# A change to a kernel

A Trainium2 kernel in raw Bass. Each change is traced through the code before it is run; then its result is given, and at the end why.

## The inputs

From the reference program:

~~~python
D_MODEL = 1024
BATCH = 1
SEQ = 2048
DEPTH = 1
DEC_BATCH = 8
DEC_SEQ = 4
PAST_LEN = 16384
PAGE_SIZE = 128
ML_HEADS = 4
ML_DK = D_MODEL // 8
ML_DV = D_MODEL // 8
ML_WIDTH = ML_HEADS * ML_DV
ML_CHUNK = 64
GATE_SOFTCAP = 15.0
SWA_HEADS = 8
SWA_KV_HEADS = 2
SWA_HD = D_MODEL // 16
SWA_GROUP = SWA_HEADS // SWA_KV_HEADS
SWA_WIDTH = SWA_HEADS * SWA_HD
WINDOW = 128
REL_BUCKETS = 32
REL_MAX_DIST = 128
MIX_WIDTH = ML_WIDTH + SWA_WIDTH
D_FF = -(-8 * D_MODEL // (3 * 256)) * 256
ALPHA = (2.0 * DEPTH) ** 0.25
BETA = (8.0 * DEPTH) ** -0.25
LN_EPS = 1e-5
NORM_EPS = 1e-6
NEG_INF = -1e30
IN_SIZES = (ML_HEADS * ML_DK, ML_HEADS * ML_DK, ML_WIDTH, ML_WIDTH, ML_HEADS, ML_HEADS,
            SWA_WIDTH, SWA_KV_HEADS * SWA_HD, SWA_KV_HEADS * SWA_HD)
VALUE_COL_GROUPS = (2, 8)
IN_COLS = sum(IN_SIZES)
kernel_name = "hymba_mlstm_swa_sink_step"
_drawn_inputs = setup_inputs
def setup_inputs(seed: int = 0) -> dict:
    key = jax.random.key(seed)
    ks = jax.random.split(key, 20)
    f32 = jnp.float32
    def nrm(k, shape, s):
        return jax.random.normal(k, shape, f32) * s
    wb = min(WINDOW, PAST_LEN)
    col_scale = jnp.concatenate([jnp.full((n,), BETA if i in VALUE_COL_GROUPS else 1.0, f32)
                                 for i, n in enumerate(IN_SIZES)])
    return {
        "x_prompt": nrm(ks[0], (BATCH, SEQ, D_MODEL), 1.0),
        "x_sample": nrm(ks[1], (DEC_BATCH, DEC_SEQ, D_MODEL), 1.0),
        "state_mlstm_C": nrm(ks[2], (DEPTH, DEC_BATCH, ML_HEADS, ML_DK, ML_DV), 0.05),
        "state_mlstm_n": nrm(ks[3], (DEPTH, DEC_BATCH, ML_HEADS, ML_DK), 0.1),
        "state_mlstm_m": nrm(ks[4], (DEPTH, DEC_BATCH, ML_HEADS), 1.0),
        "cache_swa_k": nrm(ks[5], (DEPTH, DEC_BATCH, wb, SWA_KV_HEADS, SWA_HD), 1.0),
        "cache_swa_v": nrm(ks[6], (DEPTH, DEC_BATCH, wb, SWA_KV_HEADS, SWA_HD), BETA),
        "w_in": nrm(ks[7], (DEPTH, D_MODEL, IN_COLS), D_MODEL ** -0.5) * col_scale,
        "b_igate": nrm(ks[8], (DEPTH, ML_HEADS), 0.1),
        "b_fgate": jnp.linspace(3.0, 6.0, ML_HEADS, dtype=f32)[None] + nrm(ks[9], (DEPTH, ML_HEADS), 0.1),
        "ml_norm_g": 1.0 + nrm(ks[10], (DEPTH, ML_WIDTH), 0.02),
        "swa_sinks": nrm(ks[11], (DEPTH, SWA_HEADS), 0.5),
        "rel_bias": nrm(ks[12], (REL_BUCKETS, SWA_HEADS), 0.1),
        "w_out": nrm(ks[13], (DEPTH, MIX_WIDTH, D_MODEL), BETA * MIX_WIDTH ** -0.5),
        "ln1_g": 1.0 + nrm(ks[14], (DEPTH, D_MODEL), 0.02),
        "ln1_b": nrm(ks[15], (DEPTH, D_MODEL), 0.02),
        "w_ffn_in": nrm(ks[16], (DEPTH, D_MODEL, 2 * D_FF), BETA * D_MODEL ** -0.5),
        "w_ffn_out": nrm(ks[17], (DEPTH, D_FF, D_MODEL), BETA * D_FF ** -0.5),
        "ln2_g": 1.0 + nrm(ks[18], (DEPTH, D_MODEL), 0.02),
        "ln2_b": nrm(ks[19], (DEPTH, D_MODEL), 0.02),
    }
def setup_inputs(seed=0):
    import zlib
    import numpy as np
    out = dict(_drawn_inputs(seed))
    spreads = {}
    factors = {'ml_norm_g': 24.666,
     'swa_sinks': 200.0,
     'rel_bias': 110.453,
     'ln1_g': 7.837,
     'ln1_b': 7.769,
     'ln2_g': 24.083,
     'ln2_b': 23.638}
    for name, (base, spread) in spreads.items():
        noise = np.random.default_rng([zlib.crc32(name.encode()), seed]).standard_normal(out[name].shape)
        drawn = base * np.exp(spread * noise) if base else spread * noise
        out[name] = jnp.asarray(drawn.astype(out[name].dtype))
    for name, factor in factors.items():
        out[name] = (out[name] * factor).astype(out[name].dtype)
    return out
~~~

## The kernel

This version passes the check below. Parts that the changes do not touch are left out, as marked.

~~~python
from contextlib import ExitStack
import numpy as np
import concourse.bass as bass
from concourse import mybir
F32 = mybir.dt.float32
F32R = mybir.dt.float32r
ALU = mybir.AluOpType
ACT = mybir.ActivationFunctionType
AX = mybir.AxisListType
P = 128
D = 1024
KD = D // P
SEQ = 2048
DB, DT = 8, 4
NS = DB * DT
NT = SEQ + NS
NG = 5
TG = NT // NG
TOK = 104
NTT = TG // TOK
H = 4
C = 128
# ... lines 23 to 26 left out
FF = 2816
KF = FF // P
HALF = KF // 2
NPROJ = 22
MQ, MK, MV, MO, SQ, SK, SV = 0, 4, 8, 12, 16, 20, 21
QD, KD_SWA = H * P, 64
ML_SCALE = float(P) ** -0.5
SWA_SCALE = 64.0 ** -0.5
ALPHA = 2.0 ** 0.25
LN_EPS = 1e-5
NORM_EPS = 1e-6
CAP = 15.0
NEG = -1e30
HJ = 384
assert NG * TG == NT and NTT * TOK == TG
class Steps:
    def __init__(self, eng, sem, turn=0, each=0):
        self.eng, self.sem, self.turn, self.each, self.k = eng, sem, turn, each, 0
    def __call__(self, ins):
        self.k += 1
        ins.then_inc(self.sem, 1)
        self.eng.wait_ge(self.sem, self.turn * self.each + self.k)
    def end(self):
        assert self.k == self.each, (self.sem, self.k)
class Store:
    def __init__(self, nc, ctx):
        self.nc, self.ctx = nc, ctx
    def sb(self, name, shape, dt=F32):
        return self.ctx.enter_context(self.nc.sbuf_tensor(name, shape, dt))
    def ps(self, name, shape):
        return self.ctx.enter_context(self.nc.psum_tensor(name, shape, F32))
    def sem(self, name):
        return self.nc.alloc_semaphore(name)
# ... lines 60 to 76 stand in the diff
        g_zero = m.sem("p_g_zero")
        g_in = m.sem("p_g_in")
        g_hi = m.sem("p_g_hi")
        g_split = m.sem("p_g_split")
        raw_in = [m.sem(f"p_raw_in{s}") for s in range(2)]
        hi_done = [m.sem(f"p_hi{s}") for s in range(2)]
        lo_done = [m.sem(f"p_lo{s}") for s in range(2)]
        acc_full = m.sem("p_acc_full")
        acc_free = m.sem("p_acc_free")
# ... lines 86 to 112 stand in the diff
                    load(i, s)
                for s in range(2):
# ... lines 115 to 137 stand in the diff
                    act.wait_ge(g_in, 16)
# ... lines 139 to 147 stand in the diff
                    nc.gpsimd.tensor_tensor(wlo[:, s], raw[:, s], whi[:, s].bitcast(F32),
# ... lines 149 to 187 stand in the diff
                        n = s * NG + g
                        dve.wait_ge(acc_full, i * (2 * NG) + NG + n + 1)
                        nc.vector.tensor_copy(out[:, s, g * TG:(g + 1) * TG],
                                                     acc[(n + NG) % 2][:, 0:TG]).then_inc(acc_free, 1)
def gates(nc, io, keep):
    cols, bias, bias_prev, ident = keep["cols"], keep["bias"], keep["bias_prev"], keep["ident"]
    with ExitStack() as ctx:
        m = Store(nc, ctx)
        gi = m.sb("gi", [H, NT])
        gf = m.sb("gf", [H, NT])
        b = m.sb("b", [H, NT])
        run = m.sb("run", [H, NT])
        xs = m.sb("xs", [H, 2, NT])
        ue = m.sb("ue", [64, NT])
        start = m.sb("start", [H, SEQ])
        small = m.sb("small", [H, 32])
        m0 = m.sb("m0_sb", [H, DB])
        m_last = m.sb("m_last", [H, DB])
        mprev = m.sb("mprev", [H, NC])
        relb = m.sb("relb", [32, 8])
        onehot = m.sb("onehot", [32, HJ])
        outside = m.sb("outside", [8, HJ])
        ext = m.sb("ext_sb", [8, HJ])
        anti = m.sb("anti", [P, P])
        hank = m.sb("hank", [P, 8, 2 * W])
        srow = m.sb("srow", [32, 132])
        repl = m.sb("repl", [32, P])
        srow_all = m.sb("srow_all", [P, 132])
        smask = m.sb("smask", [P, 2, NS])
        ps = m.ps("ps", [P, 4, 512])
        pt = m.ps("pt", [P, 3, 512])
        loaded = m.sem("g_loaded")
        dve_s, act_s, pe_s, pool_s = m.sem("g_dve"), m.sem("g_act"), m.sem("g_pe"), m.sem("g_pool")
        stored = m.sem("g_stored")
        ext_out = m.sem("g_ext_out")
        ext_in = m.sem("g_ext_in")
# ... lines 224 to 227 left out
        def _(sp):
            for dst, src in ((relb[:], io["rel_bias"]), (onehot[:], io["c_onehot"]), (outside[:], io["c_outside"]),
                             (gi[:], io["gateT"][0:H]), (gf[:], io["gateT"][H:2 * H]),
# ... lines 231 to 237 left out
            sp.dma_start(hank[:], bass.AP(tensor=e, offset=0, ap=[[1, P], [HJ, 8], [1, 2 * W]])).then_inc(ext_in, 16)
            for g in range(2):
                for t in range(DT):
                    sp.dma_start(srow[g * 16 + t * J:g * 16 + t * J + J, :],
                                 bass.AP(tensor=e, offset=g * J * HJ + 127 - t, ap=[[HJ, J], [1, 132]])).then_inc(ext_in, 16)
            sp.wait_ge(act_s, SCALES)
            sp.dma_start(io["xsT"], xs[:]).then_inc(stored, 16)
# ... lines 245 to 255 left out
        def _(act):
# ... lines 257 to 266 left out
            a(nc.scalar.activation(xs[:, 1, 0:SEQ], xs[:, 1, 0:SEQ], ACT.Exp))
            a(nc.scalar.activation(xs[:, 1, SEQ:NT], xs[:, 1, SEQ:NT], ACT.Exp))
        @block.vector
        def _(dve):
# ... lines 271 to 273 left out
            v(nc.vector.tensor_copy(ext[:], ps[0:8, 0, 0:HJ]))
# ... lines 275 to 285 left out
            at = lambda r, t: r[:, SEQ + t:NT:DT]
# ... lines 287 to 295 left out
            v(nc.vector.tensor_tensor(xs[:, 0], b[:], run[:], ALU.subtract))
            v(nc.vector.tensor_copy(m_last[:], at(run, DT - 1)))
            v(nc.vector.tensor_copy(mprev[:, 1:NC], run[:, C - 1:SEQ - 1:C]))
            v(nc.vector.tensor_tensor(xs[:, 1, 0:SEQ].rearrange("h (c t) -> h c t", t=C),
                                      xs[:, 0, 0:SEQ].rearrange("h (c t) -> h c t", t=C),
                                      mprev[:].unsqueeze(2).broadcast_to([H, NC, C]), ALU.add))
            v(nc.vector.tensor_tensor(xs[:, 1, SEQ:NT].rearrange("h (c t) -> h c t", t=DT),
                                      xs[:, 0, SEQ:NT].rearrange("h (c t) -> h c t", t=DT),
                                      m0[:].unsqueeze(2).broadcast_to([H, DB, DT]), ALU.add))
            v(nc.vector.tensor_tensor(ue[0:H], gi[:], b[:], ALU.subtract))
# ... lines 306 to 312 left out
            for i in range(4):
                dve.wait_ge(pe_s, 5 + i)
                src = ps[:, i, :].rearrange("p (h k) -> p h k", k=2 * W)
# ... lines 316 to 322 left out
            for half in range(2):
                v(nc.vector.tensor_tensor(sb[:, half, P:].rearrange("p (b t) -> p b t", t=DT),
                                          smask[:, half].rearrange("p (b t) -> p b t", t=DT),
                                          srow_all[:, P:132].unsqueeze(1).broadcast_to([P, DB, DT]), ALU.add))
        @block.tensor
        def _(pe):
            q = lambda ins: ins.then_inc(pe_s, 1)
            pe.wait_ge(loaded, 16 * 11)
            q(pe.matmul(ps[0:8, 0, 0:HJ], relb[:], onehot[:], start=True, stop=True))
# ... lines 332 to 342 left out
            for i in range(4):
                q(pe.matmul(ps[:, i, :], anti[:], hank[:, 2 * i:2 * i + 2, :], start=True, stop=True))
            q(pe.matmul(pt[:, 0, 0:132], repl[:], srow[:], start=True, stop=True))
def prompt(nc, io, keep):
    cols, bias, bias_prev, ident = keep["cols"], keep["bias"], keep["bias_prev"], keep["ident"]
    with ExitStack() as ctx:
# ... lines 349 to 352 left out
        xs = m.sb("xs_b", [P, 2, H, 2, C])
# ... lines 354 to 384 left out
        m0, m3 = m.ps("m0b", [P, 512]), m.ps("m3b", [P, 512])
        m12 = m.ps("m12", [P, 2, 512])
        w01 = m.ps("w01", [P, 2, 512])
        w2, w3 = m.ps("w2b", [P, 512]), m.ps("w3b", [P, 512])
        heads_out = m12[:, :, 0:258].rearrange("p b (h e) -> p b h e", e=P + 1)
        const_in, zeroed, fence = m.sem("c_const"), m.sem("c_zeroed"), m.sem("c_fence")
        loaded = [m.sem(f"c_loaded{s}") for s in range(2)]
        names = ("k_turned v_turned scores sv_turned win out_ml state_up p_turned swa_out h_turned o_turned "
                 "e_ready qs_ready sv_ready nmx_ready p_ready kw_ready st_ready den_ready hn_ready ml_mixed "
                 "ow_ready msq_ready snk_arg sq_ready v_copied d_exp eo_ready p_exp pt_copied ssq_ready root_ready snk_exp "
                 "u_ready gate_sum gate_inv gate_ready bias_whole chunk_done").split()
        S = {n: m.sem("c_" + n) for n in names}
        each = dict.fromkeys(names, 1) | dict.fromkeys(("win", "p_turned", "nmx_ready", "p_exp", "pt_copied"), 4)
        dve_s = m.sem("c_dve")
        DVE_STEPS = 13
        AHEAD = 2
        mix_out = [m.sem(f"c_mix_out{s}") for s in range(2)]
        kv_out, st_out = m.sem("c_kv_out"), m.sem("c_st_out")
        def wait(eng, name, c, k=1):
            eng.wait_ge(S[name], c * each[name] + k + 1)
        block = ctx.enter_context(nc.Block())
        @block.sync
        def _(sp):
            def load(c, s):
                tok = bass.ds(c * C, C)
                sp.dma_start(inp[:, s], io["projT"][0:20, :, tok].rearrange("t p n -> p t n")).then_inc(loaded[s], 16)
                sp.dma_start(kwin[:, s], bass.AP(tensor=io["projT"].tensor, offset=SK * P * NT - W + c * C,
                                                 ap=[[NT, P], [1, 2 * W]])).then_inc(loaded[s], 16)
                sp.dma_start(svT[:, s], io["projT"][SV, :, tok]).then_inc(loaded[s], 16)
                sp.dma_start(xs[:, s].rearrange("p h w n -> p (h w) n"),
                             bass.AP(tensor=io["xsT"].tensor, offset=c * C, ap=[[0, P], [NT, 2 * H], [1, C]])).then_inc(loaded[s], 16)
            def store(c, s):
                sp.dma_start(io["mixT"][:, :, bass.ds(c * C, C)].rearrange("t p n -> p t n"), mix[:, s]).then_inc(mix_out[s], 16)
            for dst, src in ((causal[:], io["c_causal"]), (sinks[:], bass.AP(tensor=io["sinks"].tensor, offset=0, ap=[[0, P], [1, 8]])), (gml[:], io["g_ml"])):
                sp.dma_start(dst, src).then_inc(const_in, 16)
            for s in range(2):
                load(s, s)
            sp.dma_start(io["p_k"], io["projT"][SK, :, SEQ - W:SEQ]).then_inc(kv_out, 16)
            sp.dma_start(io["p_v"], io["projT"][SV, :, SEQ - W:SEQ]).then_inc(kv_out, 16)
            with sp.Fori(0, NC // 2 - 1) as i:
                for s in range(2):
# ... lines 426 to 428 left out
                    load(2 * i + 2 + s, s)
                    wait(sp, "chunk_done", 2 * i + s)
                    sp.wait_ge(const_in, 48)
                    store(2 * i + s, s)
            for s in range(2):
                wait(sp, "chunk_done", NC - 2 + s)
                store(NC - 2 + s, s)
# ... lines 436 to 443 left out
        def _(pool):
# ... lines 445 to 454 left out
            def chunk(i, s):
# ... lines 456 to 458 left out
                nc.gpsimd.tensor_tensor(expo[:], xs[:, s, :, 0], causal[:].unsqueeze(1).broadcast_to([P, H, C]),
                                        ALU.add).then_inc(S["e_ready"], 1)
                wait(pool, "out_ml", c, 0)
                nc.gpsimd.tensor_tensor(qs[:], inp[:, s, MQ:MQ + 4], xs[:, s, :, 1], ALU.mult).then_inc(S["qs_ready"], 1)
# ... lines 463 to 467 left out
            for s in range(2):
                chunk(0, s)
                if s == 0:
                    wait(pool, "nmx_ready", 0, 4)
                    nc.gpsimd.tensor_copy(bias[:, :, 0:W], bias_prev[:]).then_inc(S["bias_whole"], 1)
            with pool.Fori(1, NC // 2) as i:
# ... lines 474 to 476 left out
        def _(pe):
# ... lines 478 to 485 left out
            def turn_window(c, r, bank):
                wait(pe, "p_exp", c, r + 1)
                for g in range(2):
                    for half in range(2):
                        last = pe.transpose(bank[:, (2 * g + half) * W:(2 * g + half + 1) * W],
                                            pw[:, r % 2, g, half * W:half * W + W], ident[:])
                last.then_inc(S["p_turned"], 1)
            def window_values(c, s, r):
                wait(pe, "pt_copied", c, r + 1)
                for g in range(2):
                    for half in range(2):
                        last = pe.matmul(w3[:, r * P + g * 64:r * P + g * 64 + 64], ptw[:, r % 2, 2 * g + half],
                                         vs[:, s if half else 1 - s, g * 64:g * 64 + 64],
                                         start=(half == 0), stop=(half == 1))
# ... lines 500 to 504 left out
            def chunk(i, s, more):
# ... lines 506 to 540 left out
                if more:
# ... lines 542 to 547 left out
                if more:
# ... lines 549 to 562 left out
            with pe.Fori(0, NC // 2 - 1) as i:
# ... lines 564 to 568 left out
        def _(act):
# ... lines 570 to 576 left out
            def copy_turned(c, r):
                wait(act, "p_turned", c, r + 1)
                nc.scalar.activation(ptw[:, r % 2].rearrange("p a q -> p (a q)"), (m3 if r == 1 else w2)[:], ACT.Copy).then_inc(S["pt_copied"], 1)
            def scale_queries(s):
                nc.scalar.activation(sq8[:], inp[:, s, SQ:SQ + 4], ACT.Copy, scale=SWA_SCALE).then_inc(S["sq_ready"], 1)
            def chunk(i, s, more):
# ... lines 583 to 590 left out
                nc.scalar.activation(vaug[:, :, 0:P], m12[:, 0].rearrange("p (h e) -> p h e", e=P), ACT.Copy).then_inc(S["v_copied"], 1)
# ... lines 592 to 597 left out
                if more:
# ... lines 599 to 612 left out
                if more:
# ... lines 614 to 619 left out
            with act.Fori(0, NC // 2 - 1) as i:
# ... lines 621 to 625 left out
        def _(dve):
            def window_max(v, c, r, first=False):
                wait(dve, "win", c, 2 * (r // 2) + 2)
                if not first:
                    wait(dve, "p_exp", c, r - 1)
                dve.sem_inc(fence, 1)
                for g in range(2):
                    a, hd = 2 * r + g, g * J + r
                    last = nc.vector.tensor_tensor_reduce(
                        sw[:, r % 2, g], w01[:, g, (r % 2) * 256:(r % 2) * 256 + 256], bias[:, hd], 1.0,
                        sinks[:, a:a + 1], ALU.add, ALU.max, mx[:, a:a + 1])
                v(last)
                nc.vector.tensor_scalar(nmx[:, 2 * r:2 * r + 2], mx[:, 2 * r:2 * r + 2], -1.0, None,
                                        ALU.mult).then_inc(S["nmx_ready"], 1)
            def chunk(i, s, more):
# ... lines 641 to 643 left out
                emcol = cols[:, bass.ds(c, 1), 32:32 + H]
                sc_b = xs[:, s, :, 1]
                dve.wait_ge(loaded[s], i * 64 + 64)
                wait(dve, "d_exp", c, 0)
                nc.vector.tensor_copy(ucol[:, s].unsqueeze(1), cols[:, bass.ds(c, 1), 0:H]).then_inc(S["u_ready"], 1)
# ... lines 649 to 652 left out
                nc.vector.scalar_tensor_tensor(prob[:].rearrange("p h t -> p (h t)"), m12[:, 1], ML_SCALE,
                                               decay[:].rearrange("p h t -> p (h t)"), ALU.mult, ALU.mult).then_inc(S["p_ready"], 1)
                wait(dve, "k_turned", c)
                nc.vector.scalar_tensor_tensor(kw[:], m0[:].rearrange("p (h e) -> p h e", e=P), ML_SCALE,
                                               decay[:, :, C - 1:C].broadcast_to([P, H, P]), ALU.mult, ALU.mult).then_inc(S["kw_ready"], 1)
                window_max(v, c, 2)
                window_max(v, c, 3)
                wait(dve, "nmx_ready", c, 4)
                nc.vector.tensor_tensor(snk[:], sinks[:], nmx[:], ALU.add).then_inc(S["snk_arg"], 1)
                wait(dve, "gate_sum", c)
                nc.vector.reciprocal(gate[:], gate[:]).then_inc(S["gate_inv"], 1)
                wait(dve, "out_ml", c)
                nc.vector.tensor_copy(den[:].rearrange("p (b h) -> p b h", h=2).unsqueeze(3),
                                      heads_out[:, :, :, P:P + 1]).then_inc(S["den_ready"], 1)
                wait(dve, "state_up", c)
                for h in range(H):
                    last = nc.vector.scalar_tensor_tensor(state[:, h], state[:, h], sc_b[:, h, C - 1:C],
                                                          (m3, m0)[h // 2][:, (h % 2) * 129:(h % 2) * 129 + 129],
                                                          ALU.mult, ALU.add)
                last.then_inc(S["st_ready"], 1)
                wait(dve, "den_ready", c)
                v(nc.vector.scalar_tensor_tensor(rec[:], den[:], -1.0, den[:], ALU.mult, ALU.max))
                v(nc.vector.tensor_tensor(rec[:].unsqueeze(1), rec[:].unsqueeze(1), emcol, ALU.max))
                v(nc.vector.reciprocal(rec[:], rec[:]))
                wait(dve, "ssq_ready", c)
                v(nc.vector.tensor_tensor(root[:], ssq[:], rec[:], ALU.mult))
                v(nc.vector.tensor_tensor(root[:], root[:], rec[:], ALU.mult))
                nc.vector.tensor_scalar(root[:], root[:], 1.0 / P, NORM_EPS, ALU.mult, ALU.add).then_inc(S["msq_ready"], 1)
                wait(dve, "root_ready", c)
                v(nc.vector.reciprocal(root[:], root[:]))
                v(nc.vector.tensor_tensor(rec[:], rec[:], root[:], ALU.mult))
                nc.vector.tensor_tensor(hn[:].rearrange("p (b h) e -> p b h e", h=2), heads_out[:, :, :, 0:P],
                                        rec[:].rearrange("p (b h) -> p b h", h=2).unsqueeze(3).broadcast_to([P, 2, 2, P]),
# ... lines 686 to 700 stand in the diff
                nc.vector.tensor_tensor(mix[:, s, 0:4].rearrange("p h t -> p (h t)"), m3[:],
                                        gate[:].rearrange("p h t -> p (h t)"), ALU.mult).then_inc(S["ml_mixed"], 1)
# ... lines 703 to 708 stand in the diff
            dve.wait_ge(const_in, 48)
            dve.wait_ge(zeroed, 4)
            ahead = Steps(dve, dve_s)
            window_max(ahead, 0, 0, True)
            window_max(ahead, 0, 1, True)
            with dve.Fori(0, NC // 2 - 1) as i:
                for s in range(2):
                    chunk(i, s, True)
            for s in range(2):
                chunk(NC // 2 - 1, s, s == 0)
            dve.wait_ge(S["st_ready"], NC + 1)
            nc.vector.tensor_copy(nlast[:].unsqueeze(2), state[:, :, P:P + 1]).then_inc(dve_s, 1)
def sample(nc, io, keep):
    cols, ident, sbias = keep["cols"], keep["ident"], keep["sbias"]
    with ExitStack() as ctx:
        m = Store(nc, ctx)
        inp = m.sb("s_inp", [P, NPROJ, NS])
        xs = m.sb("s_xs", [P, H, 2, NS])
        state = m.sb("s_state", [P, DB * H, P + 1])
        n0 = m.sb("s_n0", [P, DB * H])
        kc = m.sb("s_kc", [P, DB, W])
        vc = m.sb("s_vc", [P, DB, P])
        causal = m.sb("s_causal", [NS, NS])
        sinkcol = m.sb("s_sinkcol", [P, 1])
        gml = m.sb("s_gml", [P, H])
        expo = m.sb("s_expo", [NS, H, NS])
        decay = m.sb("s_decay", [NS, H, NS])
        prob = m.sb("s_prob", [NS, H, NS])
        vaug = m.sb("s_vaug", [NS, H, P + 1])
        ktok = m.sb("s_ktok", [NS, H, P])
        kw = m.sb("s_kw", [NS, DB, H, P])
        qs = m.sb("s_qs", [P, H, DB * (NS + DT)])
# ... lines 741 to 751 left out
        kv = m.ps("s_kv", [P, 2, 512])
        upd = m.ps("s_upd", [P, 2, 512])
        ho = m.ps("s_ho", [P, 2, 512])
        sc = m.ps("s_sc", [P, 512])
        wi = m.ps("s_wi", [P, 512])
        heads_out = ho[0:NS, :, 0:258].rearrange("p b (h e) -> p b h e", e=P + 1)
        names = "loaded zeroed v_done a_done kv_turned scores win p_turned win_out heads up h_turned stored".split()
        S = {n: m.sem("s_" + n) for n in names}
        LOADS = 12
        block = ctx.enter_context(nc.Block())
        sig = {n: m.sem("s_v_" + n) for n in ("expo", "prob", "kw", "nmx", "snk", "wprob", "pt", "den", "msq", "hn", "state", "mixed", "tok", "qb", "qs")}
        @block.sync
        def _(sp):
            tok = slice(SEQ, NT)
            for dst, src in (
                    (inp[:], io["projT"][:, :, tok].rearrange("t p n -> p t n")),
                    (xs[:].rearrange("p h w n -> p (h w) n"),
                     bass.AP(tensor=io["xsT"].tensor, offset=SEQ, ap=[[0, P], [NT, 2 * H], [1, NS]])),
# ... lines 770 to 776 left out
            for i, a in enumerate("kv"):
# ... lines 778 to 790 left out
        def _(pe):
            pe.wait_ge(S["loaded"], 16 * LOADS)
            for i, a in enumerate((SK, SV)):
# ... lines 794 to 802 left out
            for b in range(DB):
                half, rows = b // 4, slice(32 * (b % 4), 32 * (b % 4) + 32)
                q = qb[:, b].rearrange("p g t j -> p (g t j)")
                pe.matmul(wi[rows, half * 160:half * 160 + W], q, kc[:, b], start=True, stop=True)
                last = pe.matmul(wi[rows, half * 160 + W:half * 160 + 160], q, inp[:, SK], start=True, stop=True)
# ... lines 808 to 817 left out
            for half in range(2):
                pe.transpose(wi[:, half * P:half * P + P], swin[:, half, 0:W], ident[:])
                last = pe.transpose(wi[0:NS, 256 + half * P:256 + half * P + P], swin[:, half, W:W + NS], ident[:])
# ... lines 821 to 830 left out
            for b in range(DB):
                half, c = b // 4, slice(32 * (b % 4), 32 * (b % 4) + 32)
                pe.matmul(sc[:, b * 32:b * 32 + 32], vc[:, b], pt1[:, half, c], start=True, stop=False)
                last = pe.matmul(sc[:, b * 32:b * 32 + 32], kvtok[:, 1], pt2[:, half, c], start=False, stop=True)
# ... lines 835 to 840 left out
        def _(act):
# ... lines 842 to 847 left out
            for half in range(2):
                a(nc.scalar.activation(swin[:, half], swin[:, half], ACT.Exp, bias=nmx[:, half:half + 1],
                                       accum_out=psums[:, half:half + 1]))
# ... lines 851 to 858 left out
        def _(dve):
# ... lines 860 to 867 left out
            for h in range(H):
                last = nc.vector.scalar_tensor_tensor(expo[:, h], xs[0:NS, h, 0], cols[0:NS, NC, h:h + 1], causal[:],
                                                      ALU.add, ALU.add)
            last.then_inc(sig["expo"], 1)
            for h in range(H):
                last = nc.vector.tensor_tensor(
                    qs[:, h].rearrange("p (b r) -> p b r", r=NS + DT)[:, :, 0:DT],
                    inp[:, MQ + h].rearrange("p (b t) -> p b t", t=DT), xs[:, h, 1].rearrange("p (b t) -> p b t", t=DT), ALU.mult)
# ... lines 876 to 899 left out
            for half in range(2):
                last = nc.vector.tensor_scalar(swin[:, half], swin[:, half], snk[:, half:half + 1], None, ALU.mult)
# ... lines 902 to 922 left out
            for b in range(DB):
                dve.wait_ge(S["up"], b + 1)
                for h in range(H):
                    last = nc.vector.scalar_tensor_tensor(
                        state[:, b * H + h], state[:, b * H + h], xs[:, h, 1, DT * b + DT - 1:DT * b + DT],
# ... lines 928 to 940 left out
def layer(nc, io):
    OUT1, IN, OUT2 = 8, 2 * KF, 16
    FIRST = OUT1 + IN
# ... lines 944 to 946 left out
    BANKS = 4
    NORMS = 2 * NTT
    with ExitStack() as ctx:
        m = Store(nc, ctx)
        raw = m.sb("l_raw", [P, 2, HALF, P])
        whi = m.sb("l_whi", [P, 2, HALF, P], F32R)
        wlo = m.sb("l_wlo", [P, 2, HALF, P], F32R)
        ah = m.sb("ah", [P, KD, TG], F32R)
        al = m.sb("al", [P, KD, TG], F32R)
        mixr = m.sb("mixr", [P, KD, TG])
        nxt = m.sb("nxt", [P, KD, TG])
        res = m.sb("res", [P, KD, TG])
        hh = m.sb("hh", [P, KF, TG], F32R)
        hl = m.sb("hl", [P, KF, TG], F32R)
        hbuf = m.sb("hbuf", [P, TG])
        silu = m.sb("silu", [P, 2, TG])
# ... lines 963 to 965 left out
        gb1 = m.sb("gb1", [P, 2, KD])
# ... lines 967 to 970 left out
        acc = m.ps("l_acc", [P, BANKS, 512])
        turned = m.ps("turned", [P, 2, 512])
        back = m.ps("back", [P, 2, 512])
        S = {n: m.sem("l_" + n) for n in
             "const_in mix_in x_in hi_done lo_done slab_done evac mix_split ta_full tb_full normed root_arg root_done "
             "x1_split silu_done h_hi h_split mix_hi y_ready moved".split()}
        raw_in = [m.sem(f"l_raw_in{s}") for s in range(2)]
        y_out = [m.sem(f"l_y_out{s}") for s in range(2)]
        dve_s = m.sem("l_dve")
        fences = m.sem("l_fences")
# ... lines 981 to 986 left out
        def _(sp):
            def slab8(i, s):
                sp.dma_start(raw[:, s, 0:KD], io["wB"][bass.ds(i, 1)].rearrange("a p k n -> (a p) k n")).then_inc(raw_in[s], 16)
            def slab11(i, s):
                sp.dma_start(raw[:, s], io["w2"][bass.ds(i, 1)].rearrange("a p k n -> (a p) k n")).then_inc(raw_in[s], 16)
            def stream(base, lo, hi, load, off):
                with sp.Fori(lo, hi) as u:
                    for s in range(2):
                        sp.wait_ge(S["lo_done"], base + 2 * u + s - 1)
                        apart(sp)
                        load(2 * u + s + off, s)
            def mixed(g):
                sp.dma_start(mixr[:], io["mixT"][:, :, bass.ds(g * TG, TG)].rearrange("t p n -> p t n")).then_inc(S["mix_in"], 16)
            def tokens(g):
                sp.dma_start(nxt[:], io["xT"][bass.ds(g, 1)].rearrange("a p k n -> (a p) k n")).then_inc(S["x_in"], 16)
# ... lines 1002 to 1005 left out
            row = lambda a: bass.AP(tensor=io[a].tensor, offset=0, ap=[[0, TOK], [1, D]])
# ... lines 1007 to 1009 left out
            with sp.Fori(0, NG - 1) as g:
                at = g * SLABS + FIRST
# ... lines 1012 to 1021 left out
            stream((NG - 1) * SLABS + FIRST, 0, 8, slab11, 0)
        @block.gpsimd
        def _(pool):
            def rest(base, lo, hi, k):
                with pool.Fori(lo, hi) as u:
                    for s in range(2):
                        pool.wait_ge(S["hi_done"], base + 2 * u + s + 1)
                        nc.gpsimd.tensor_tensor(wlo[:, s, 0:k], raw[:, s, 0:k], whi[:, s, 0:k].bitcast(F32), ALU.subtract).then_inc(S["lo_done"], 1)
            rest(0, 0, FIRST // 2, KD)
            with pool.Fori(0, NG - 1) as g:
                at = g * SLABS + FIRST
                rest(at, 0, HEAD, HALF)
                rest(at + 2 * HEAD, 0, OUT1 // 2, KD)
                rest(at + OUT1, HEAD, 8, HALF)
                rest(at + OUT1 + OUT2, 0, KF, KD)
            rest((NG - 1) * SLABS + FIRST, 0, 8, HALF)
        @block.scalar
        def _(act):
            def rounded(n, k):
                for s in range(2):
                    act.wait_ge(raw_in[s], n // 2 * 16 + 16 if isinstance(n, int) else n * 8 + 16)
                    act.wait_ge(S["slab_done"], n + s + 1)
                    act.wait_ge(S["const_in"], CONSTS)
                    nc.scalar.activation(whi[:, s, 0:k], raw[:, s, 0:k], ACT.Copy).then_inc(S["hi_done"], 1)
# ... lines 1046 to 1049 left out
            def store(g, i):
                act.wait_ge(S["y_ready"], g * NTT + i + 1)
                act.dma_start(io["y"][bass.ds(g * TG + i * TOK, TOK), :], nrm[:, i % 2]).then_inc(y_out[i % 2], 16)
            def gated(g, base, j, s):
# ... lines 1054 to 1056 left out
                nc.scalar.activation(silu[:, s], acc[:, 2 * s, 0:TG], ACT.Silu).then_inc(S["silu_done"], 1)
            def pairs(g, base, lo, hi, last):
                with act.Fori(lo // 2, hi // 2 - last) as q:
                    for s in range(2):
                        rounded(base + 4 * q + 2 * s + 2, KD)
                        gated(g, base, 2 * q + s, s)
                if last:
                    rounded(base + 2 * hi - 2, KD)
                    gated(g, base, hi - 2, 0)
                    rounded(base + 2 * hi, HALF)
                    gated(g, base, hi - 1, 1)
            for s in range(2):
                act.sem_inc(y_out[s], 16)
            for s in range(2):
                act.wait_ge(raw_in[s], 16)
                nc.scalar.activation(whi[:, s, 0:KD], raw[:, s, 0:KD], ACT.Copy).then_inc(S["hi_done"], 1)
            with act.Fori(1, 5) as u:
                rounded(u * 2, KD)
# ... lines 1075 to 1077 left out
            with act.Fori(0, NG - 1) as g:
                at = g * SLABS + FIRST
                norm = g * NORMS + NTT
                rounded(at + 2, HALF)
                rounded(at + 4, KD)
                with act.Fori(1, OUT1 // 2) as u:
                    rounded(at + 4 + 2 * u, KD)
                rounded(at + OUT1 + 2 * HEAD, HALF)
                for t in range(HEAD, 8):
                    rounded(at + OUT1 + 2 * t + 2, HALF if t < 7 else KD)
                    if t < HEAD + NTT:
                        root(norm + t - HEAD)
                for i in range(NTT):
                    rounded(at + OUT1 + OUT2 + 2 * i + 2, KD)
                    gated(g + 1, at + OUT1 + OUT2, i, i % 2)
                    root(norm + NTT + i)
                    store(g, i)
                pairs(g + 1, at + OUT1 + OUT2, NTT, KF, 1)
            at = (NG - 1) * SLABS + FIRST
            with act.Fori(1, 8) as u:
                rounded(at + 2 * u, HALF)
            for i in range(NTT):
                root((NG - 1) * NORMS + NTT + i)
                store(NG - 1, i)
            for s in range(2):
                act.wait_ge(y_out[s], 16 + 16 * NG * NTT // 2)
        @block.tensor
        def _(pe):
            def slab(n, s, bank, hx, lx, k0, k, total):
                pe.wait_ge(S["lo_done"], n + 1)
                for c in range(k):
                    a = k0 + c
                    pe.matmul(acc[:, bank, 0:TG], whi[:, s, c], hx[:, a], start=(a == 0), stop=False)
                    pe.matmul(acc[:, bank, 0:TG], whi[:, s, c], lx[:, a], start=False, stop=False)
                    last = pe.matmul(acc[:, bank, 0:TG], wlo[:, s, c], hx[:, a], start=False, stop=(a == total - 1))
                last.then_inc(S["slab_done"], 1)
            def tile(n, m, b):
                pe.wait_ge(S["evac"], m + 1)
                slab(n, b % 2, b, ah, al, 0, KD, KD)
# ... lines 1117 to 1120 left out
            def turn(src, i):
                for k in range(KD):
# ... lines 1123 to 1125 left out
            def turn_back(g, i):
                pe.wait_ge(S["x1_split"], g * NTT + i + 1)
                for k in range(KD):
# ... lines 1129 to 1134 left out
            with pe.Fori(0, OUT1 // BANKS) as q:
# ... lines 1136 to 1145 left out
            with pe.Fori(0, IN // BANKS) as q:
                for b in range(BANKS):
                    tile(q * BANKS + b + OUT1, q * BANKS + b + OUT1, b)
            with pe.Fori(0, NG - 1) as g:
                at = g * SLABS + FIRST
                ta = g * TILES + FIRST
# ... lines 1152 to 1179 left out
                with pe.Fori(NTT // 2, KF // 2) as q:
                    for b in range(BANKS):
                        tile(ai + q * BANKS + b, ti + q * BANKS + b, b)
            at, ta = (NG - 1) * SLABS + FIRST, (NG - 1) * TILES + FIRST
            pe.wait_ge(S["h_split"], NG * KF + 2)
            with pe.Fori(0, 2) as q:
# ... lines 1186 to 1188 left out
            for i in range(NTT):
                pe.wait_ge(S["normed"], (NG - 1) * NORMS + NTT + i)
                turn(res, i)
        @block.vector
        def _(dve):
# ... lines 1194 to 1196 left out
            def split_mix(turn):
                nc.vector.tensor_copy(ah[:], mixr[:]).then_inc(S["mix_hi"], 1)
                dve.wait_ge(S["mix_hi"], turn + 1)
                nc.vector.tensor_tensor(al[:], mixr[:], ah[:].bitcast(F32), ALU.subtract).then_inc(S["mix_split"], 1)
            def add(dst, t, bank, slab):
                dve.wait_ge(S["slab_done"], slab + 3)
                nc.vector.scalar_tensor_tensor(dst[:, t], dst[:, t], ALPHA, acc[:, bank, 0:TG], ALU.mult, ALU.add).then_inc(S["evac"], 1)
            def normed(v, n, g, i, second):
# ... lines 1205 to 1214 left out
                nc.vector.tensor_scalar(nrm[:, i % 2], turned_tok, mv[:, 0:1], rstd[:, 1:2],
                                        ALU.subtract, ALU.mult).then_inc(S["normed"], 1)
            def split(v, g, i):
# ... lines 1218 to 1224 left out
                v(nc.vector.tensor_tensor(nxt[:, :, t], nxt[:, :, t], gb1[:, 1].unsqueeze(2).broadcast_to([P, KD, TOK]), ALU.add))
                v(nc.vector.tensor_copy(ah[:, :, t], nxt[:, :, t]))
                nc.vector.tensor_tensor(al[:, :, t], nxt[:, :, t], ah[:, :, t].bitcast(F32), ALU.subtract).then_inc(S["x1_split"], 1)
# ... lines 1228 to 1231 left out
            def gated(g, base, tiles, j, s):
# ... lines 1233 to 1235 left out
                nc.vector.tensor_tensor(hbuf[:], silu[:, s], acc[:, 2 * s + 1, 0:TG], ALU.mult).then_inc(S["evac"], 2)
                dve.wait_ge(S["evac"], tiles + 2 * j + 2 + BANKS)
                at = bass.ds(j, 1)
                nc.vector.tensor_copy(hh[:, at], hbuf[:].unsqueeze(1)).then_inc(S["h_hi"], 1)
                dve.wait_ge(S["h_hi"], g * KF + j + 1)
                nc.vector.tensor_tensor(hl[:, at], hbuf[:].unsqueeze(1), hh[:, at].bitcast(F32), ALU.subtract).then_inc(S["h_split"], 1)
# ... lines 1242 to 1244 left out
            dve.wait_ge(S["x_in"], 16)
# ... lines 1246 to 1255 left out
            with dve.Fori(0, KF // 2) as q:
# ... lines 1257 to 1259 left out
            with dve.Fori(0, NG - 1) as g:
                at = g * SLABS + FIRST
                ta = g * TILES + FIRST
# ... lines 1263 to 1270 left out
                dve.wait_ge(S["x_in"], g * 16 + 32)
# ... lines 1272 to 1287 left out
                with dve.Fori(NTT // 2, KF // 2) as q:
# ... lines 1289 to 1291 left out
            at = (NG - 1) * SLABS + FIRST
            for t in range(8):
                add(res, t, t % BANKS, at + 2 * t + 1)
            v = Steps(dve, dve_s, NG - 1, v.each)
            v.k = before
            for i in range(NTT):
                normed(v, (NG - 1) * NORMS + NTT + i, NG - 1, i, True)
                output(v, (NG - 1) * NORMS + NTT + i, i)
def bass_hymba_step(nc, io):
    io["projT"] = nc.dram_tensor("projT", [NPROJ, P, NT], F32, kind="Internal").ap()
    io["gateT"] = nc.dram_tensor("gateT", [8, NT], F32, kind="Internal").ap()
    io["xsT"] = nc.dram_tensor("xsT", [H, 2, NT], F32, kind="Internal").ap()
    io["ext"] = nc.dram_tensor("ext", [8, HJ], F32, kind="Internal").ap()
    io["mixT"] = nc.dram_tensor("mixT", [8, P, NT], F32, kind="Internal").ap()
    project(nc, io)
    with ExitStack() as ctx:
        m = Store(nc, ctx)
        keep = {
# ... lines 1310 to 1314 left out
            "ident_in": m.sem("ident_in"),
# ... lines 1316 to 1325 left out
def constants():
# ... lines 1327 to 1335 left out
    smask = np.stack([np.where(half * 4 + row[:, None] // 32 == seq, 0.0, NEG) for half in range(2)], 1)
    s, t = np.arange(C)[:, None], np.arange(C)
    ds, dt = np.arange(NS)[:, None], np.arange(NS)
    return {
# ... lines 1340 to 1344 left out
        "c_causal_s": np.where((ds <= dt) & (ds // DT == dt // DT), 0.0, NEG),
# ... lines 1346 to 1350 left out
def layout(a):
# ... lines 1352 to 1356 left out
    out = {
        "xT": np.ascontiguousarray(x.reshape(NG, TG, KD, P).transpose(0, 3, 2, 1)),
        "wA": slabs(w[:, cols], KD),
        "wG": np.ascontiguousarray(w[:, gates].reshape(KD, P, 8).transpose(1, 0, 2)),
    }
    swa = [512 + (g * J + j) * 64 + d for j in range(J) for g in range(2) for d in range(64)]
    w1 = slabs(f("w_ffn_in")[0], KD)
    out.update({
        "wB": np.concatenate([slabs(f("w_out")[0][[*range(512), *swa]], KD), w1.reshape(2, KF, P, KD, P).swapaxes(0, 1).reshape(2 * KF, P, KD, P)]),
        "w2": f("w_ffn_out")[0].reshape(2, HALF, P, KD, P).transpose(3, 0, 2, 1, 4).reshape(2 * KD, P, HALF, P),
        "g1": f("ln1_g").reshape(KD, P).T, "b1": f("ln1_b").reshape(KD, P).T, "g2": f("ln2_g"), "b2": f("ln2_b"),
# ... lines 1368 to 1386 left out
OUTS = {
    "y": [NT, D],
# ... lines 1389 to 1391 left out
def kernel(**inputs):
# ... lines 1393 to 1396 left out
    io = {n: nc.dram_tensor("in_" + n, a.shape, F32, kind="ExternalInput").ap() for n, a in arrays.items()}
# ... lines 1398 to 1403 left out
    return (
        one(o["y"][0:SEQ]), np.ascontiguousarray(o["y"][SEQ:NT]).reshape(DB, DT, D),
# ... lines 1406 to 1409 left out
~~~

## The check

Each version is built for the chip and then run in the instruction-level simulator with its race detector on. The run must end, and the outputs must be finite and agree with the reference within bounds. A version can fail by a data race, a semaphore race, a deadlock, NaN or inf, wrong values, a read of memory that it has not written, or a refusal by the build. The simulator fills memory that was never written with NaN and refuses most reads of bytes that still belong to an earlier tile. The race detector takes semaphore waits and drains, with what follows from them, as order. Queue order serves between TensorE's matmuls and transposes, except in the row-tile case below; on another engine it does not order a compute instruction's write after an earlier compute instruction's read, whatever the distance. It also counts as data races, when nothing orders them, two engines on one PSUM bank and 32-partition quadrant, reads included; two matmuls from different row tiles of one tiling mode into one bank and quadrant; and two Pool instructions in which different Q7 cores both read or both write the same 16 partitions, the cores being counted from each operand's start partition. A wait on an engine's compute instruction covers its earlier compute instructions. Most reads of SBUF or PSUM bytes last written under another tensor's name are refused, padding included.

## Change 1, to the kernel above

~~~diff
--- before.py
+++ after.py
@@ -60,17 +60,19 @@
 def project(nc, io):
     with ExitStack() as ctx:
         m = Store(nc, ctx)
+        XK, XR = KD // 2, 3
         xh = m.sb("xh", [P, KD, NT], F32R)
         xl = m.sb("xl", [P, KD, NT], F32R)
-        xraw = m.sb("xraw", [P, KD, TG])
+        xraw = m.sb("xraw", [P, XR, XK, TG])
+        graw = m.sb("graw", [P, KD, P])
         raw = m.sb("raw", [P, 2, KD, P])
         whi = m.sb("whi", [P, 2, KD, P], F32R)
         wlo = m.sb("wlo", [P, 2, KD, P], F32R)
         ghi = m.sb("ghi", [P, KD, P], F32R)
         glo = m.sb("glo", [P, KD, P], F32R)
         out = m.sb("out", [P, 2, NT])
-        grow = m.sb("grow", [8, NT])
-        acc = [m.ps(f"acc{i}", [P, 512]) for i in range(2)]
+        grow = m.sb("grow", [8, 2, TG])
+        acc = [m.ps(f"acc{i}", [P, 512]) for i in range(8)]
         x_in = m.sem("p_x_in")
         x_hi = m.sem("p_x_hi")
         x_split = m.sem("p_x_split")
@@ -86,27 +88,44 @@
         out_free = [m.sem(f"p_out_free{s}") for s in range(2)]
         g_stored = m.sem("p_g_stored")
         ITER = NPROJ // 2
+        FIRST = 3 * NG
         block = ctx.enter_context(nc.Block())
+        def half(t, h):
+            return t[:, h % 2 * XK:h % 2 * XK + XK, h // 2 * TG:h // 2 * TG + TG]
         @block.sync
         def _(sp):
             def load(i, s):
                 sp.dma_start(raw[:, s], io["wA"][bass.ds(i * 2 + s, 1)].rearrange("a p k n -> (a p) k n")).then_inc(raw_in[s], 16)
-            def store(i, s):
-                sp.wait_ge(acc_free, (i * 2 + s + 2) * NG)
+            def load_x(h):
+                sp.dma_start(xraw[:, h % XR], io["xT"][h // 2, :, h % 2 * XK:h % 2 * XK + XK]).then_inc(x_in, 16)
+            def store(i, s, tiles=None):
+                sp.wait_ge(acc_free, tiles or (i * 2 + s + 2) * NG)
                 sp.wait_ge(g_in, 16)
                 sp.dma_start(io["projT"][bass.ds(i * 2 + s, 1)].rearrange("a p n -> (a p) n"),
                              out[:, s]).then_inc(out_free[s], 16)
+            def store_gates(g):
+                sp.wait_ge(acc_free, 3 * g + 1)
+                sp.dma_start(io["gateT"][:, g * TG:g * TG + TG], grow[:, g % 2]).then_inc(g_stored, 16)
+            load_x(0)
             sp.wait_ge(g_zero, 1)
-            sp.dma_start(raw[:, 0, :, 0:8], io["wG"]).then_inc(g_in, 16)
-            sp.dma_start(xraw[:], io["xT"][0]).then_inc(x_in, 16)
-            sp.wait_ge(g_split, 1)
+            sp.dma_start(graw[:, :, 0:8], io["wG"]).then_inc(g_in, 16)
+            load_x(1)
             for s in range(2):
                 load(0, s)
-            with sp.Fori(1, NG) as g:
-                sp.wait_ge(x_split, g)
-                sp.wait_ge(g_in, 16)
-                sp.dma_start(xraw[:], io["xT"][bass.ds(g, 1)].rearrange("a p k n -> (a p) k n")).then_inc(x_in, 16)
-            with sp.Fori(1, ITER) as i:
+            load_x(2)
+            for h in range(XR, 2 * NG):
+                sp.wait_ge(x_split, h - XR + 1)
+                load_x(h)
+                if h >= 5 and h % 2:
+                    store_gates((h - 5) // 2)
+            for s in range(2):
+                sp.wait_ge(lo_done[s], 1)
+                load(1, s)
+            for g in range(NG - 2, NG):
+                store_gates(g)
+            for s in range(2):
+                store(0, s, FIRST)
+            with sp.Fori(2, ITER) as i:
                 for s in range(2):
                     sp.wait_ge(lo_done[s], i)
                     sp.wait_ge(g_in, 16)
@@ -115,23 +134,28 @@
                     store(i - 1, s)
             for s in range(2):
                 store(ITER - 1, s)
-            sp.wait_ge(acc_free, NG)
-            sp.dma_start(io["gateT"], grow[:]).then_inc(g_stored, 16)
-            sp.wait_ge(g_stored, 16)
+            sp.wait_ge(g_stored, 16 * NG)
             for s in range(2):
                 sp.wait_ge(out_free[s], 16 * (ITER + 1))
         @block.scalar
         def _(act):
+            def round_x(h):
+                act.wait_ge(x_in, h * 16 + 16)
+                nc.scalar.activation(half(xh, h), xraw[:, h % XR], ACT.Copy).then_inc(x_hi, 1)
+            round_x(0)
             act.wait_ge(g_in, 16)
-            nc.scalar.activation(ghi[:], raw[:, 0], ACT.Copy).then_inc(g_hi, 1)
-            with act.Fori(0, NG) as g:
-                act.wait_ge(x_in, g * 16 + 16)
-                act.wait_ge(g_in, 16)
-                nc.scalar.activation(xh[:, :, bass.ds(g * TG, TG)], xraw[:], ACT.Copy).then_inc(x_hi, 1)
+            nc.scalar.activation(ghi[:], graw[:], ACT.Copy).then_inc(g_hi, 1)
+            round_x(1)
             for s in range(2):
                 act.wait_ge(raw_in[s], 16)
                 nc.scalar.activation(whi[:, s], raw[:, s], ACT.Copy).then_inc(hi_done[s], 1)
-            with act.Fori(1, ITER) as i:
+            for h in range(2, 2 * NG):
+                round_x(h)
+            for s in range(2):
+                act.wait_ge(raw_in[s], 32)
+                act.wait_ge(acc_full, FIRST - 1 + s)
+                nc.scalar.activation(whi[:, s], raw[:, s], ACT.Copy).then_inc(hi_done[s], 1)
+            with act.Fori(2, ITER) as i:
                 for s in range(2):
                     act.wait_ge(raw_in[s], i * 16 + 16)
                     act.wait_ge(acc_full, (i * 2 + s) * NG)
@@ -139,9 +163,9 @@
                     nc.scalar.activation(whi[:, s], raw[:, s], ACT.Copy).then_inc(hi_done[s], 1)
         @block.gpsimd
         def _(pool):
-            nc.gpsimd.memset(raw[:, 0], 0.0).then_inc(g_zero, 1)
+            nc.gpsimd.memset(graw[:], 0.0).then_inc(g_zero, 1)
             pool.wait_ge(g_hi, 1)
-            nc.gpsimd.tensor_tensor(glo[:], raw[:, 0], ghi[:].bitcast(F32), ALU.subtract).then_inc(g_split, 1)
+            nc.gpsimd.tensor_tensor(glo[:], graw[:], ghi[:].bitcast(F32), ALU.subtract).then_inc(g_split, 1)
             with pool.Fori(0, ITER) as i:
                 for s in range(2):
                     pool.wait_ge(hi_done[s], i + 1)
@@ -149,39 +173,55 @@
                                             ALU.subtract).then_inc(lo_done[s], 1)
         @block.tensor
         def _(pe):
-            def product(bank, hi, lo, g):
+            def product(bank, hi, lo, g, halves=False):
                 for k in range(KD):
+                    if halves and k % XK == 0:
+                        pe.wait_ge(x_split, 2 * g + k // XK + 1)
                     xs = slice(g * TG, (g + 1) * TG)
                     pe.matmul(acc[bank][:, 0:TG], hi[:, k], xh[:, k, xs], start=(k == 0), stop=False)
                     pe.matmul(acc[bank][:, 0:TG], hi[:, k], xl[:, k, xs], start=False, stop=False)
                     last = pe.matmul(acc[bank][:, 0:TG], lo[:, k], xh[:, k, xs], start=False, stop=(k == KD - 1))
-                return last
+                last.then_inc(acc_full, 1)
             pe.wait_ge(g_split, 1)
             for g in range(NG):
-                pe.wait_ge(x_split, g + 1)
-                if g >= 2:
-                    pe.wait_ge(acc_free, g - 1)
-                product(g % 2, ghi, glo, g).then_inc(acc_full, 1)
-            with pe.Fori(0, ITER) as i:
+                for j, (hi, lo) in enumerate(((ghi, glo), *((whi[:, s], wlo[:, s]) for s in range(2)))):
+                    t = 3 * g + j
+                    if g == 0 and j:
+                        pe.wait_ge(lo_done[j - 1], 1)
+                    if t >= 6:
+                        pe.wait_ge(acc_free, t - 5)
+                    product(2 + t % 6, hi, lo, g, halves=(j == 0))
+            with pe.Fori(1, ITER) as i:
                 for s in range(2):
                     pe.wait_ge(lo_done[s], i + 1)
                     for g in range(NG):
                         n = s * NG + g
                         pe.wait_ge(acc_free, i * (2 * NG) + NG + n - 1)
-                        product((n + NG) % 2, whi[:, s], wlo[:, s], g).then_inc(acc_full, 1)
+                        product((n + NG) % 2, whi[:, s], wlo[:, s], g)
         @block.vector
         def _(dve):
+            def split_x(h):
+                dve.wait_ge(x_hi, h + 1)
+                nc.vector.tensor_tensor(half(xl, h), xraw[:, h % XR], half(xh, h).bitcast(F32),
+                                        ALU.subtract).then_inc(x_split, 1)
             for s in range(2):
                 dve.sem_inc(out_free[s], 16)
-            with dve.Fori(0, NG) as g:
-                dve.wait_ge(x_hi, g + 1)
-                xs = bass.ds(g * TG, TG)
-                nc.vector.tensor_tensor(xl[:, :, xs], xraw[:], xh[:, :, xs].bitcast(F32),
-                                        ALU.subtract).then_inc(x_split, 1)
+            split_x(0)
+            split_x(1)
             for g in range(NG):
-                dve.wait_ge(acc_full, g + 1)
-                nc.vector.tensor_copy(grow[:, g * TG:(g + 1) * TG], acc[g % 2][0:8, 0:TG]).then_inc(acc_free, 1)
-            with dve.Fori(0, ITER) as i:
+                if g < NG - 1:
+                    split_x(2 * g + 2)
+                    split_x(2 * g + 3)
+                for j in range(3):
+                    t = 3 * g + j
+                    if j == 0 and g >= 2:
+                        dve.wait_ge(g_stored, 16 * (g - 1))
+                    dve.wait_ge(acc_full, t + 1)
+                    if j == 0:
+                        nc.vector.tensor_copy(grow[:, g % 2], acc[2 + t % 6][0:8, 0:TG]).then_inc(acc_free, 1)
+                    else:
+                        nc.vector.tensor_copy(out[:, j - 1, g * TG:(g + 1) * TG], acc[2 + t % 6][:, 0:TG]).then_inc(acc_free, 1)
+            with dve.Fori(1, ITER) as i:
                 for s in range(2):
                     dve.wait_ge(out_free[s], i * 16 + 16)
                     for g in range(NG):
@@ -686,15 +726,14 @@
                                         ALU.mult).then_inc(S["hn_ready"], 1)
                 wait(dve, "snk_exp", c)
                 wait(dve, "p_exp", c, 4)
-                if more:
-                    wait(dve, "bias_whole", 0)
-                    window_max(v, c + 1, 0)
-                    window_max(v, c + 1, 1)
                 v(nc.vector.tensor_tensor(snk[:], snk[:], psums[:, s], ALU.add))
                 v(nc.vector.reciprocal(snk[:], snk[:]))
                 wait(dve, "swa_out", c)
                 nc.vector.tensor_tensor(ow[:].rearrange("p r (g d) -> p (r g) d", g=2), w3[:].rearrange("p (a d) -> p a d", d=64),
                                         snk[:].unsqueeze(2).broadcast_to([P, 8, 64]), ALU.mult).then_inc(S["ow_ready"], 1)
+                if more:
+                    wait(dve, "bias_whole", 0)
+                    window_max(v, c + 1, 0)
                 dve.wait_ge(mix_out[s], i * 16 + 16)
                 wait(dve, "h_turned", c)
                 wait(dve, "gate_ready", c)
@@ -703,6 +742,7 @@
                 wait(dve, "o_turned", c)
                 nc.vector.tensor_copy(mix[:, s, 4:8].rearrange("p h t -> p (h t)"), w2[:]).then_inc(S["chunk_done"], 1)
                 if more:
+                    window_max(v, c + 1, 1)
                     assert v.k == DVE_STEPS + AHEAD, v.k
                 else:
                     dve.sem_inc(dve_s, AHEAD)
~~~

### Trace

1. Hunks in order.
 - `project` buffers: `xraw` becomes three half-group slots, `graw` is new, `grow` becomes two slots, and `acc` becomes 8 banks.
 - Sync queue: `load_x`, `store_gates`, new early loads and stores, and loops starting at 2. Semaphores touched include `x_in`, `x_split`, `g_stored`, `acc_free`, `lo_done`.
 - Scalar: `round_x` per half; weights 0 are rounded early, weights 1 after `FIRST - 1 + s`.
 - Pool: memset and split now use `graw`.
 - Tensor: 15 mixed tiles on banks 2..7, then the old loop from 1.
 - Vector: `split_x`, 15 evacuations, a `g_stored` wait, loop from 1.
 - `prompt`: the two look-ahead `window_max` calls move later.

2. Space, in bytes per partition.
 - `xh` and `xl`: 66560 each, 133120 together.
 - `xraw` 3·4·416·4 = 19968; `graw` 4096; `raw`, `whi`, `wlo` 8192 each = 24576.
 - `ghi`, `glo` 8192 together; `out` 16640; `grow` 3328.
 - The total is 209920. The Trainium skill's SBUF page gives 224 KiB less 16 KiB, or about 208 KiB, so about 2,900 bytes remain. `project` runs before `keep` is made.
 - PSUM: eight 2 KiB tensors fill the 16 KiB exactly. It fits.

3. Shapes. For h=5, `half(xh, 5)` is k 4:8, tokens 832:1248; the source `io["xT"][2, :, 4:8]` is [128,4,416]. `xraw[:, 2]` is [128,4,416]. ACT and DVE operands agree and lie in SBUF.

4. `graw` first reads. The Pool memset covers all of it and increments `g_zero`; sync waits on it, then the DMA fills columns 0:8. Scalar waits `g_in` 16 before `ghi`, and Pool waits `g_hi` before `glo`. Every byte is written under that name before it is read.

5. Does reuse of an `xraw` slot race? `load_x(3)` waits `x_split` ≥ 1, which follows `split_x(0)`, itself behind `x_hi` ≥ 1. At h=9 the wait is 7, so `split_x(6)` is done. Both readers of the slot have finished.

6. Does `x_in` identify which half landed? The sync queue issues `load_x(0)`, waits only `g_zero`, issues `load_x(1)`, then two weight loads, then `load_x(2)`. No wait on `x_in` or `x_split` stands between these three. Each does `.then_inc(x_in, 16)` on the same semaphore.
 - Scalar's `round_x(0)` waits `x_in` ≥ 16, `round_x(1)` ≥ 32, `round_x(2)` ≥ 48.
 - The skill's DMA page says that a DMA's 16 engines post their increments independently, and that a wait for 16·(k+1) can pass early when a second DMA on the semaphore is in flight. It also denies FIFO completion per issuing engine.
 - With loads 0 and 1 in flight, the count can reach 16 from increments of both, or 32 with some from load 2. `round_x(0)` may then read `xraw[:, 0]` before it has landed.
 - Later trips keep it: `load_x(3)` can be issued after `x_split` 1 while loads 1 and 2 are unfinished. The old code had one load in flight, each behind `x_split`. This stays open and is a semaphore fault.

7. Does `g_stored` show the same? DVE at g=2 waits `g_stored` ≥ 16, meant for store 0, before rewriting `grow[:, 0]`. Store 1 is issued at h=7 once `acc_free` ≥ 4, the copy of tile 3, which comes before that DVE wait and needs nothing from `g_stored`. Stores 0 and 1 can therefore both be in flight when the wait for 16 is evaluated, and either can supply it. A second instance of the fault, with `grow` slot 0 exposed.

8. PSUM banks. Tile t uses bank 2 + t % 6; t=6 waits `acc_free` ≥ 1, t=14 waits 9. The Fori loop starts on bank 1 with wait 10+5+0−1 = 14, on banks 0 and 1, which the first 15 tiles never used. At n=2 it waits 16, the evacuation of n=0. DVE's first loop wait is `acc_full` ≥ 16, matching 15 tiles plus one.

9. Weights. `load(1, s)` waits `lo_done[s]` 1. The second `whi` rounding waits `acc_full` 14 and 15; the last readers are t=13 and t=14, so both match. Pool's second `wlo` follows `hi_done` 2, hence the same wait. In the loop at i=2 scalar waits `acc_full` ≥ 20 for s=0, which is 15 + 5.

10. `out` and its stores. `store(0, s, FIRST)` waits `acc_free` ≥ 15. DVE at i=1 waits `out_free[s]` ≥ 32: the initial 16 plus that store. `store(1, 0)` waits 20. Only one store per slot is in flight, unlike `g_stored`.

11. Deadlock in `project`? Sync at h=5 needs `acc_free` 1, after `split_x` 2 and 3 and tile 0; loads 2 and 3 are already issued. At h=7 it needs 4, with loads 4 and 5 issued; at h=9 it needs 7, with load 7 issued. DVE's g=2 wait needs store 0, issued at h=5. Stores 3 and 4 need `acc_free` 10 and 13; DVE waits stores 1 and 2 at g=3 and g=4, both issued within the loop. No cycle appears.

12. `prompt`: `window_max(v, c+1, 0)` rewrites `nmx` after `wait(dve, "p_exp", c, 4)`, and `snk` has already been formed from it. Step count per chunk is unchanged, two moved calls with one `v` each. The `r=1` call now follows `chunk_done`. Whether scalar or tensor needs `nmx_ready` of c+1 before supplying `h_turned` or `o_turned` lies in omitted lines; nothing is concluded from it.

13. Weighing. The first fault met is `x_in` at the start of the program: three unordered DMAs feed one counter that is waited on in stages. `g_stored` follows later with the same shape. A stale read of `xraw` would be the consequence, but the direct description is a wait that different increments can meet. The forecast is a semaphore race, the residual chance being a detector that takes one queue's DMAs as completing in order.

Verdict before the run: it fails with a semaphore race (chance of passing: 17 in 100).

### Result

The version failed with a semaphore race.

~~~text
SemaphoreRace: Activation (I-158) waits for semaphore $100 p_x_in >= 16, which can be met by SP (I-52) (incremented it to 16) and also by SP (I-58) (incremented it to 48): on hardware the wait may pass after either.
~~~

## Trying a fix

Step 6 found it: `p_x_in` >= 16 is the wait of `round_x(0)`; SP I-52, reaching 16, fits `load_x(0)`, and I-58, reaching 48, fits `load_x(2)`. Each slot needs its own counter. Step 7's `g_stored` needs the same, one per `grow` slot.

~~~diff
--- before.py
+++ after.py
@@ -74,5 +74,5 @@
         grow = m.sb("grow", [8, 2, TG])
         acc = [m.ps(f"acc{i}", [P, 512]) for i in range(8)]
-        x_in = m.sem("p_x_in")
+        x_in = [m.sem(f"p_x_in{s}") for s in range(XR)]
         x_hi = m.sem("p_x_hi")
         x_split = m.sem("p_x_split")
@@ -87,5 +87,5 @@
         acc_free = m.sem("p_acc_free")
         out_free = [m.sem(f"p_out_free{s}") for s in range(2)]
-        g_stored = m.sem("p_g_stored")
+        g_stored = [m.sem(f"p_g_stored{s}") for s in range(2)]
         ITER = NPROJ // 2
         FIRST = 3 * NG
@@ -98,5 +98,5 @@
                 sp.dma_start(raw[:, s], io["wA"][bass.ds(i * 2 + s, 1)].rearrange("a p k n -> (a p) k n")).then_inc(raw_in[s], 16)
             def load_x(h):
-                sp.dma_start(xraw[:, h % XR], io["xT"][h // 2, :, h % 2 * XK:h % 2 * XK + XK]).then_inc(x_in, 16)
+                sp.dma_start(xraw[:, h % XR], io["xT"][h // 2, :, h % 2 * XK:h % 2 * XK + XK]).then_inc(x_in[h % XR], 16)
             def store(i, s, tiles=None):
                 sp.wait_ge(acc_free, tiles or (i * 2 + s + 2) * NG)
@@ -106,5 +106,5 @@
             def store_gates(g):
                 sp.wait_ge(acc_free, 3 * g + 1)
-                sp.dma_start(io["gateT"][:, g * TG:g * TG + TG], grow[:, g % 2]).then_inc(g_stored, 16)
+                sp.dma_start(io["gateT"][:, g * TG:g * TG + TG], grow[:, g % 2]).then_inc(g_stored[g % 2], 16)
             load_x(0)
             sp.wait_ge(g_zero, 1)
@@ -135,5 +135,6 @@
             for s in range(2):
                 store(ITER - 1, s)
-            sp.wait_ge(g_stored, 16 * NG)
+            for s in range(2):
+                sp.wait_ge(g_stored[s], 16 * ((NG + 1 - s) // 2))
             for s in range(2):
                 sp.wait_ge(out_free[s], 16 * (ITER + 1))
@@ -141,5 +142,5 @@
         def _(act):
             def round_x(h):
-                act.wait_ge(x_in, h * 16 + 16)
+                act.wait_ge(x_in[h % XR], h // XR * 16 + 16)
                 nc.scalar.activation(half(xh, h), xraw[:, h % XR], ACT.Copy).then_inc(x_hi, 1)
             round_x(0)
@@ -216,5 +217,5 @@
                     t = 3 * g + j
                     if j == 0 and g >= 2:
-                        dve.wait_ge(g_stored, 16 * (g - 1))
+                        dve.wait_ge(g_stored[g % 2], 16 * (g // 2))
                     dve.wait_ge(acc_full, t + 1)
                     if j == 0:
~~~

A slot's next load follows `x_split`, hence the scalar wait on that slot, so no uncounted increment can meet it. A `grow` slot's next store follows `acc_free`, behind the vector wait. The final counts are 48 and 32, for three and two stores. Three semaphores are added and no buffer. The remaining risk is the moved `window_max` calls in `prompt`: left-out scalar and tensor lines could close a cycle with the later `r=1` call. Chance of passing: 77 in 100.

The patched version passed the check.

The run confirms that the patched version meets the check, with the later `window_max` calls kept; it was not run on a chip. It does not test the `g_stored` hunks alone. The patch cures the fault: each wait counts loads or stores of one slot. It adds no wait between loads and keeps the three `xraw` slots and both `grow` slots. It gives up nothing of the change but takes three more semaphores.

## Why change 1 failed

The rule, in the message and on the Trainium skill's DMA page, is that one semaphore fed by two DMAs in flight does not tell, short of their full count, which has landed. An increment that a wait does not count is harmless when it is ordered after that wait, or after the increments that the wait counted.

In the original kernel each later `xraw` load stood behind `sp.wait_ge(x_split, g)`, so one load was in flight at a time.

A chip could be harmed: the skill page reports stale data read on trn2 when two DMAs in flight shared a semaphore. Here `round_x(0)` could round a part of `xraw[:, 0]` that has not landed. No run of this kernel on a chip is shown.

The trace in hindsight. The forecast of the trace was right. Step 6 decided it, and the message confirms its first wait. Recounted and holding: 209920 bytes in step 2; `acc_free` 14 and 16 in step 8; 14, 15 and 20 in step 9; `acc_free` 4 for store 1 in step 7.

Step 7's second fault is real by the same rule, though the message does not reach it. In the patched version `g_stored[g % 2]` is waited for `16 * (g // 2)`, and the next store from that slot follows the copy that this wait guards. The pass also bears out, for the simulator, that the buffers fit, as step 2 says, and that there is no cycle in `project`, as step 11 says. Step 12 left `h_turned` and `o_turned` open on omitted lines; the patched version keeps that move and passes.

To carry over. When a change deepens a single DMA buffer into several slots, count the loads or stores that can be in flight on each semaphore. If a staged wait can be met while two are in flight, the count does not identify the slot that landed.
